# A change to a kernel

A Trainium2 kernel in raw Bass. Each change is traced through the code before it is run; then its result is given, and at the end why.

## The inputs

From the reference program:

~~~python
D_MODEL = 1024
BATCH = 1
SEQ = 256
DEPTH = 2
GRID_W = 64
CTX_LEN = 256
N_MLSTM_HEADS = 4
MLSTM_HEAD_DIM = 64
MLSTM_WIDTH = N_MLSTM_HEADS * MLSTM_HEAD_DIM
MLSTM_CHUNK = 64
N_DIFF_HEADS = 4
DIFF_QK_DIM = 64
DIFF_V_DIM = 2 * DIFF_QK_DIM
DIFF_WIDTH = N_DIFF_HEADS * DIFF_V_DIM
Q_BLOCK = 128
ROPE_BASE = 10000.0
CONV_WIDTH = 256
CONV_KERNEL = 31
MIX_WIDTH = MLSTM_WIDTH + DIFF_WIDTH + CONV_WIDTH
IN_SPLITS = (MLSTM_WIDTH, MLSTM_WIDTH, MLSTM_WIDTH, MLSTM_WIDTH, 4 * N_MLSTM_HEADS,
             2 * N_DIFF_HEADS * DIFF_QK_DIM, 2 * N_DIFF_HEADS * DIFF_QK_DIM, DIFF_WIDTH,
             2 * CONV_WIDTH)
D_IN = sum(IN_SPLITS)
D_FF = 2816
N_EXPERTS = 8
TOP_K = 2
D_FF_EXPERT = 1408
EPS = 1e-6
M_INIT = -1e30
kernel_name = 'hymba_style_mlstm_diffattn_conformer_moe_dit'
F32 = jnp.float32
~~~

The reference program's inputs, by name, type and shape:

~~~text
x: float32 [1, 256, 1024]
c: float32 [1, 1024]
ctx: float32 [1, 256, 1024]
c_ctx: float32 [1024]
w_mod: float32 [2, 1024, 6144]
b_mod: float32 [2, 6144]
g_norm1: float32 [2, 1024]
w_in: float32 [2, 1024, 3088]
b_gates: float32 [2, 16]
g_mlstm: float32 [2, 256]
lambda_q1: float32 [2, 64]
lambda_k1: float32 [2, 64]
lambda_q2: float32 [2, 64]
lambda_k2: float32 [2, 64]
g_subln: float32 [2, 128]
w_dw: float32 [2, 31, 256]
b_dw: float32 [2, 256]
g_conv_ln: float32 [2, 256]
b_conv_ln: float32 [2, 256]
w_out: float32 [2, 1024, 1024]
g_norm2: float32 [2, 1024]
w_ffn_gate: float32 [1, 1024, 2816]
w_ffn_up: float32 [1, 1024, 2816]
w_ffn_down: float32 [1, 2816, 1024]
w_router: float32 [1, 1024, 8]
b_router: float32 [1, 8]
w_exp_gate: float32 [1, 8, 1024, 1408]
w_exp_up: float32 [1, 8, 1024, 1408]
w_exp_down: float32 [1, 8, 1408, 1024]
g_final: float32 [1024]
~~~

## The kernel

This version passes the check below. Parts that the changes do not touch are left out, as marked.

~~~python
import math
from contextlib import ExitStack
import numpy as np
import concourse.bass as bass
from concourse import mybir
F32 = mybir.dt.float32
ALU = mybir.AluOpType
ACT = mybir.ActivationFunctionType
AX_X = mybir.AxisListType.X
P = 128
D = 1024
KD = D // P
SEQ = 256
CTX = 256
T = CTX + SEQ
NB = T // P
DEPTH = 2
NH = 4
DH = 64
# ... lines 20 to 26 left out
NE = 8
FE = 1408
ET = FE // P
EPS = 1e-6
NEG = -1e30
CHUNK = 256
SLOT = KD * CHUNK
RING = 8
# ... lines 35 to 40 stand in the diff
          "ak1": 1808, "av0": 2064, "av1": 2320, "ca": 2576, "cg": 2832}
GATE_COL = 1024
def fields(sizes):
    at, out = 0, {}
    for name, n in sizes:
        out[name] = (at, n)
# ... lines 47 to 53 stand in the diff
                        ("g_final", KD), ("w_router", KD * NE), ("b_router", NE)])
def sequence_block(direction, block):
    return block if direction == 0 else [1, 0, 3, 2][block]
# ... lines 57 to 69 left out
        self.plan, self.handle, self.name, self.count = plan, handle, name, 0
    def tick(self, key):
        self.count += 1
        self.plan[self.name, key] = self.count
        return self.handle, 1
    def at(self, key):
        return self.handle, self.plan[self.name, key] if self.plan.get("complete") else 1
def build(nc, A, plan):
    with ExitStack() as ctx:
        def sb(name, shape):
            return ctx.enter_context(nc.sbuf_tensor("sb_" + name, shape, F32))
        def signal(name):
            return Signal(plan, ctx.enter_context(nc.semaphore(name)), name)
        def semaphore(name):
            return ctx.enter_context(nc.semaphore(name))
        X = sb("X", [P, KD, T])
        H = sb("H", [P, KD * T])
        arena = sb("arena", [P, ET * ESLOT])
        con = sb("con", [P, NCONST])
        small = sb("small", [P, NSMALL])
        rstd = sb("rstd", [P, T])
        modc = sb("modc", [P, DEPTH, 48, 2])
        gain = sb("gain", [P, DEPTH, 2, KD, 2])
        cond = sb("cond", [P, KD, 2])
        kq = sb("kq", [P, NB, T])
        rows_n = sb("rows_n", [P, 6, T])
        cols = sb("cols", [P, 2, NB, 64])
        tiny = sb("tiny", [P, 512])
        ps = ctx.enter_context(nc.psum_tensor("ps", [P, 8, 512], F32))
# ... lines 99 to 101 left out
        h2 = H[:, 0:KD * SEQ].rearrange("p (k t) -> p k t", k=KD)
        comb = H[:, KD * SEQ:2 * KD * SEQ].rearrange("p (e t) -> p e t", e=NE)
        ring = arena[:, 0:RING * SLOT].rearrange("p (s n) -> p s n", s=RING)
        experts = arena[:, :].rearrange("p (f n) -> p f n", f=ET)
# ... lines 106 to 109 left out
        def take(n):
            top[0] += n
            return work[:, top[0] - n:top[0]]
        mq = take(2 * T).rearrange("p (m t) -> p m t", m=2)
        mk = take(2 * T).rearrange("p (m t) -> p m t", m=2)
# ... lines 115 to 121 stand in the diff
        cy = take(2 * T)
        w_gates = cy[:, 0:KD * GATE_ROWS].rearrange("p (k n) -> p k n", k=KD)
        cy = cy.rearrange("p (m t) -> p m t", m=2)
        tap = take(T)
# ... lines 126 to 131 left out
        row_a, row_em = kq[0:64, 0, :], kq[0:64, 1, :]
        row_b, row_m = kq[0:64, 2, :], kq[0:64, 3, :]
        W = scratch.rearrange("p (u b t) -> p u b t", u=2, b=NB)
        prob = scratch[:, 0:4 * T].rearrange("p (u c t) -> p u c t", u=2, c=2)
# ... lines 136 to 145 stand in the diff
        def par(name, l=None):
            t = field(small, SMALL, name)
            return t if l is None else t.rearrange("p (l n) -> p l n", l=DEPTH)[:, l]
        ident, ones = field(con, CONST, "ident"), field(con, CONST, "ones")
        mask = [field(con, CONST, "mask_f"), field(con, CONST, "mask_b")]
        cos, sin = field(con, CONST, "cos"), field(con, CONST, "sin")
        reset = field(con, CONST, "reset")[0:64, :]
        pick = field(con, CONST, "pick").rearrange("p (i n) -> p i n", i=2 * NH)[0:64]
        order = field(con, CONST, "order")
        eps, one = field(con, CONST, "eps"), field(con, CONST, "one")
        lam = tiny[:, 0:8].rearrange("p (l n) -> p l n", l=DEPTH)
        rs = tiny[:, 8:32].rearrange("p (u n) -> p u n", u=2)
# ... lines 158 to 164 stand in the diff
        sem_con = semaphore("constants_loaded")
        sem_x = semaphore("tokens_loaded")
        sem_gw = [semaphore(f"gate_weights_loaded_{l}") for l in range(DEPTH)]
        sem_slot = [semaphore(f"ring_slot_loaded_{s}") for s in range(RING)]
        sem_exp = [semaphore(f"expert_tile_loaded_{f}") for f in range(ET)]
        sem_out = semaphore("output_stored")
        pe_done = signal("pe_done")
        act_drained = signal("act_drained")
        dve_drained = signal("dve_drained")
        act_done = signal("act_done")
        dve_done = signal("dve_done")
        pool_done = signal("pool_done")
# ... lines 177 to 184 stand in the diff
            chunks += [("in", l, n) for n in IN_ORDER]
            if l == 0:
                chunks += [("mod", 1, i) for i in range(MOD_CHUNKS)]
            chunks += [("out", l, i) for i in range(D // CHUNK)]
# ... lines 189 to 204 left out
        def _(sp):
            sp.dma_start(small[:, :], A["small"]).then_inc(sem_small, 16)
            for n, (kind, l, i) in enumerate(chunks):
                if n == 4:
                    sp.dma_start(con[:, :], A["con"]).then_inc(sem_con, 16)
                    sp.dma_start(X[:, :, :], A["x"].rearrange("p (k t) -> p k t", k=KD)).then_inc(sem_x, 16)
                if kind == "in" and i == IN_ORDER[0]:
                    if l > 0:
                        sp.wait_ge(*pe_done.at(("cvar", l - 1)))
                        sp.wait_ge(*dve_done.at(("cn", l - 1)))
                        sp.wait_ge(*act_done.at(("mix_conv", l - 1)))
                    sp.dma_start(w_gates, A["gates"][l].rearrange("p (k n) -> p k n", k=KD)).then_inc(sem_gw[l], 16)
                if n >= RING:
                    sp.wait_ge(*pe_done.at(last_product(chunks[n - RING])))
# ... lines 219 to 227 left out
                else:
                    src = A["down"][i[0], i[1]]
                    width = min(KD, FT - KD * i[1]) * CHUNK
                sp.dma_start(ring[:, n % RING, 0:width], src[:, 0:width]).then_inc(sem_slot[n % RING], 16)
# ... lines 232 to 241 stand in the diff
            sp.wait_ge(sem_out, 16)
        @block.tensor
        def _(pe):
            opened = []
            def open_bank(key):
                n = len(opened)
                if n >= NBANK:
                    last = opened[n - NBANK]
                    drainer = act_drained if ("act_drained", last) in plan else dve_drained
                    pe.wait_ge(*drainer.at(last))
                opened.append(key)
                plan["bank", key] = n % NBANK
                return ps[:, n % NBANK, :]
# ... lines 255 to 257 left out
                return ring[:, n % RING, :].rearrange("p (k n) -> p k n", k=KD)
            def modulation(l, i):
# ... lines 260 to 273 stand in the diff
                    pe.wait_ge(sem_con, 16)
                for half in range(2):
# ... lines 276 to 280 left out
                ins.then_inc(*pe_done.tick(("ssq", l, which)))
            def project(l):
# ... lines 283 to 287 left out
                ins.then_inc(*pe_done.tick(("gates", l)))
# ... lines 289 to 305 left out
            filler = {0: [(1, i) for i in range(MOD_CHUNKS)], 1: []}
            def fill(l, n):
                for _ in range(n):
                    if filler[l]:
                        modulation(*filler[l].pop(0))
            def mlstm(l):
# ... lines 312 to 317 left out
                def products(h):
                    r0, m = DH * (h % 2), h // 2
                    for s in range(NB):
                        a = max(low(l), CTX if s >= 2 else 0)
                        o = open_bank(("kq", l, h, s))
                        pe.matmul(o[:, a:T], mk[r0:r0 + DH, m, s * P:(s + 1) * P], mq[r0:r0 + DH, m, a:T],
                                  start=True, stop=True).then_inc(*pe_done.tick(("kq", l, h, s)))
                    for d in range(2):
                        row = d * NH + h
                        for s in range(NB):
                            j = sequence_block(d, s)
                            o = open_bank(("dec", l, h, d, s))
                            for a, b in block_pairs(d, s, l):
# ... lines 331 to 336 left out
                                for x, y in spans:
                                    ins = pe.matmul(o[:, x * P:y * P], pick[:, row, :],
                                                    rows_n[0:64, j, x * P:y * P], start=True, stop=True)
                            ins.then_inc(*pe_done.tick(("dec", l, h, d, s)))
                def sums(h):
# ... lines 342 to 351 stand in the diff
                for h in range(NH):
                    products(h)
                    fill(l, 2)
                    if h == 0:
                        pe.wait_ge(*act_drained.at(("mv", l, NB - 1)))
                        pe.wait_ge(*pool_done.at(("pads", l)))
                    sums(h)
                pe.wait_ge(*dve_done.at(("hn", l)))
                for m in range(2):
# ... lines 361 to 364 left out
                    ins.then_inc(*pe_done.tick(("hT", l, m)))
# ... lines 366 to 434 left out
            def dense():
# ... lines 436 to 446 left out
                for i in range(D // CHUNK):
                    o = [open_bank(("ffn", 2 * i + m)) for m in range(2)]
                    for j in range(3):
                        w = loaded(("down", 0, (i, j)))
                        for m in range(2):
# ... lines 452 to 454 left out
                            if j == 2 and m == 0:
                                ins.then_inc(*pe_done.tick(("ffn", 2 * i)))
                        if j < 2:
                            ins.then_inc(*pe_done.tick(("down", 0, (i, j))))
                    ins.then_inc(*pe_done.tick(("ffn", 2 * i + 1)))
            def router():
                pe.wait_ge(*act_done.at(("h", 1, 1)))
                o = open_bank("logits")
                w = par("w_router").rearrange("p (k e) -> p k e", k=KD)
                for b in range(2):
                    for k in range(KD):
# ... lines 466 to 513 stand in the diff
                norm(l, 0)
                project(l)
                mlstm(l)
# ... lines 517 to 528 left out
            ins.then_inc(*pe_done.tick("final_ssq"))
        @block.scalar
        def _(act):
            f = nc.scalar.activation
            def full(key):
                act.wait_ge(*pe_done.at(key))
                return ps[:, plan.get(("bank", key), 0), :]
            def norm(l, which):
# ... lines 537 to 539 left out
                elif l == 0:
                    act.wait_ge(sem_con, 16)
                    act.wait_ge(sem_x, 16)
                else:
                    act.wait_ge(*dve_drained.at(("ffn", KD - 1)))
                for half in range(2):
                    k = slice(4 * half, 4 * half + 4)
                    f(sq[:, k, 0:T - lo], X[:, k, lo:T], ACT.Square).then_inc(*act_done.tick(("sq", l, which, half)))
                o = full(("ssq", l, which))
                f(rstd[:, 0:T - lo], o[:, 0:T - lo], ACT.Sqrt, scale=1.0 / D, bias=eps)\
                    .then_inc(*act_drained.tick(("ssq", l, which)))
                if which == 0:
                    act.wait_ge(*dve_done.at(("modc", l)))
                dst = h2 if lo else hT
                for k in range(KD):
                    act.wait_ge(*dve_done.at(("xn", l, which, k)))
                    for s in range(lo // CTX, 2):
                        a = s * SEQ - lo
# ... lines 558 to 563 stand in the diff
                f(gate_raw[0:R, :], o[0:R, :], ACT.Identity, bias=par("b_gates")[0:R, l:l + 1])\
                    .then_inc(*act_drained.tick(("gates", l)))
                act.wait_ge(*act_drained.at(("gates", l)))
# ... lines 567 to 570 left out
                f(gate_ls[0:R, :], gate_ls[0:R, :], ACT.Ln, bias=one[0:R, :]).then_inc(*act_done.tick(("gln", l)))
                for name in IN_ORDER:
                    if name == "mv":
                        for b in range(NB):
                            o = full((name, l, b))
                            f(vm[:, b, :, 0:DH], o[:, 0:MW].rearrange("p (h v) -> p h v", h=NH), ACT.Copy)\
                                .then_inc(*act_drained.tick((name, l, b)))
                        act.wait_ge(*dve_done.at(("row_m", l)))
# ... lines 579 to 603 left out
            def mlstm(l):
                lo = low(l)
                for h in range(NH):
                    for s in range(NB):
                        a = max(lo, CTX if s >= 2 else 0)
                        o = full(("kq", l, h, s))
                        if h and s == 0:
                            act.wait_ge(*dve_done.at(("w", l, h - 1, 1, NB - 1)))
                        f(kq[:, s, a:T], o[:, a:T], ACT.Copy).then_inc(*act_drained.tick(("kq", l, h, s)))
                    for d in range(2):
                        col = 32 * d + h
                        if h:
                            act.wait_ge(*pe_done.at(("pv", l, h - 1, d)))
                        elif d == 0:
                            act.wait_ge(*dve_drained.at(("cols", l)))
                        for s in range(NB):
                            o = full(("dec", l, h, d, s))
                            for a, b in block_pairs(d, s, l):
# ... lines 622 to 627 stand in the diff
            def attention(l):
                lo = low(l)
                units = [(h, t) for h in range(NH) for t in range(lo // P, NB)]
                scale = DH ** -0.5
                for n in range(len(units) + 2):
                    if n < len(units):
                        h, t = units[n]
                        nk = CTX if t < 2 else T
                        if n == 0:
                            act.wait_ge(*pe_done.at(("pv", l, NH - 1, 1)))
                        if n >= 2:
                            act.wait_ge(*pe_done.at(("aT", l) + units[n - 2]))
                        for c in range(2):
                            o = full(("s", l, h, t, c))
# ... lines 642 to 647 stand in the diff
                        o = full(("aT", l, h, t))
                        if n >= 3:
                            act.wait_ge(*pe_done.at(("o", l) + units[n - 3]))
                        f(probT[:, (n - 1) % 2, 0:nk // P, :], o[:, 0:nk].rearrange("p (b q) -> p b q", q=P), ACT.Copy)\
                            .then_inc(*act_drained.tick(("aT", l, h, t)))
                    if n >= 2:
# ... lines 654 to 659 stand in the diff
                for h in range(NH):
                    o = full(("osum", l, h))
                    if h:
                        act.wait_ge(*dve_done.at(("on", l, h - 1)))
                    f(rstd[:, lo:T], o[:, lo:T], ACT.Sqrt, scale=1.0 / DV, bias=eps)\
                        .then_inc(*act_drained.tick(("osum", l, h)))
            def conv_norm(l):
                lo = low(l)
                act.wait_ge(*dve_drained.at(("cmean", l)))
                f(kq[:, 0:2, lo:T], cy[:, :, lo:T], ACT.Square).then_inc(*act_done.tick(("csq", l)))
                o = full(("cvar", l))
                act.wait_ge(*dve_done.at(("on", l, NH - 1)))
                f(rstd[:, lo:T], o[:, lo:T], ACT.Sqrt, scale=1.0 / CW, bias=eps).then_inc(*act_drained.tick(("cvar", l)))
                act.wait_ge(*dve_done.at(("cn", l)))
                act.wait_ge(*pe_done.at(("hT", l, 1)))
# ... lines 675 to 677 left out
                ins.then_inc(*act_done.tick(("mix_conv", l)))
            def dense():
                for i in range(FT):
# ... lines 681 to 700 stand in the diff
            ins.then_inc(*act_done.tick("lamexp"))
            for l in range(DEPTH):
                norm(l, 0)
# ... lines 704 to 706 left out
                conv_norm(l)
                norm(l, 1)
                if l == 0:
# ... lines 710 to 718 stand in the diff
            f(rstd[:, 0:SEQ], ps[:, 0, 0:SEQ], ACT.Sqrt, scale=1.0 / D, bias=eps).then_inc(*act_done.tick("final_std"))
        @block.vector
        def _(dve):
            v = nc.vector
            def full(key):
                dve.wait_ge(*pe_done.at(key))
                return ps[:, plan.get(("bank", key), 0), :]
            def settled(ins, key):
# ... lines 727 to 733 stand in the diff
                for which, g in ((0, "g1"), (1, "g2")):
                    at = 24 * which + KD
                    ins = v.scalar_tensor_tensor(gain[:, l, which], modc[:, l, at:at + KD, :], 1.0,
                                                 par(g, l).unsqueeze(2).to_broadcast([P, KD, 2]), ALU.add, ALU.mult)
                ins.then_inc(*dve_done.tick(("modc", l)))
            def norm(l, which):
                lo = low(l) if which else 0
                dve.wait_ge(*act_drained.at(("ssq", l, which)))
                settled(v.reciprocal(rstd[:, 0:T - lo], rstd[:, 0:T - lo]), ("rstd", l, which))
                dve.wait_ge(*pe_done.at(("ssq", l, which)))
                for k in range(KD):
                    v.tensor_tensor(sq[:, k, 0:T - lo], X[:, k, lo:T], rstd[:, 0:T - lo], ALU.mult)\
                        .then_inc(*dve_done.tick(("xn", l, which, k)))
# ... lines 747 to 852 left out
            def attention(l):
# ... lines 854 to 864 left out
                def combine(n):
# ... lines 866 to 909 left out
            def dense():
                for i in range(FT):
                    o = full(("up", i))
                    dve.wait_ge(*act_drained.at(("gate", i)))
                    v.tensor_tensor(U[:, i, :], U[:, i, :], o, ALU.mult).then_inc(*dve_drained.tick(("up", i)))
            def router():
# ... lines 916 to 921 left out
                v.tensor_tensor(rt[:, 0], rt[:, 0], wide(r1[:, 0]), ALU.subtract).then_inc(*dve_drained.tick("logits"))
# ... lines 923 to 926 left out
                for i in range(2):
                    settled(v.tensor_reduce(r1[:, 2 + i], rt[:, 2], AX_X, ALU.max), ("top", i))
                    settled(v.tensor_tensor(rt[:, 3], rt[:, 2], wide(r1[:, 2 + i]), ALU.is_ge), ("is_top", i))
                    settled(v.tensor_tensor(rt[:, 3], rt[:, 3], ordb, ALU.mult), ("rank", i))
                    settled(v.tensor_reduce(r1[:, 4], rt[:, 3], AX_X, ALU.max), ("first", i))
# ... lines 932 to 979 stand in the diff
            q = par("lam").rearrange("p (l a d) -> p l a d", l=DEPTH, a=4)
            pr = lprod[:, 256:512].rearrange("p (a d) -> p a d", a=2 * DEPTH)
# ... lines 982 to 993 left out
            for l in range(DEPTH):
# ... lines 995 to 1006 left out
                if l == 0:
                    dense()
                    residual(0, "ffn", 40, lambda m: ("ffn", m))
                    dve.wait_ge(*dve_drained.at(("ffn", KD - 1)))
# ... lines 1011 to 1017 left out
            ins.then_inc(*dve_done.tick("final"))
        @block.gpsimd
        def _(pool):
            g = nc.gpsimd
            for l in range(DEPTH):
                s0 = low(l) // CTX
# ... lines 1024 to 1029 stand in the diff
                    w = par("w_dw", l).rearrange("p (m j) -> p m j", m=2)[:, m]
                    y = cy[:, m, :].rearrange("p (s t) -> p s t", s=2)[:, s0:2]
                    for j in range(TAPS):
                        u = upad[:, m, s0:2, j:j + SEQ]
# ... lines 1034 to 1044 left out
def constants():
    con = np.zeros((P, NCONST), np.float32)
    def put(name, value):
        a, n = CONST[name]
        con[:value.shape[0], a:a + n] = value.reshape(value.shape[0], n)
# ... lines 1050 to 1060 left out
    put("sin", (np.where(half[:, None] == 0, -1.0, 1.0) * np.sin(ang)).astype(np.float32))
    put("reset", np.broadcast_to((np.arange(T) % P != 0).astype(np.float32), (P, T)))
    pick = np.zeros((P, 2 * NH, P), np.float32)
# ... lines 1064 to 1069 stand in the diff
    return con
def column_chunks(w, width):
    return w.reshape(KD, P, -1, width).transpose(2, 1, 0, 3).reshape(-1, P, KD * width)
# ... lines 1073 to 1075 left out
def lay_out(i):
    small = np.zeros((P, NSMALL), np.float32)
    def put(name, value):
        a, n = SMALL[name]
        small[:value.shape[0], a:a + n] = value.reshape(value.shape[0], n)
# ... lines 1081 to 1117 left out
def kernel(**inputs):
# ... lines 1119 to 1122 left out
    for complete in (False, True):
        nc = _bacc.Bacc("TRN2", target_bir_lowering=False, num_devices=1)
        A = {n: nc.dram_tensor(n, a.shape, F32, kind="ExternalInput").ap() for n, a in arrays.items()}
        A["out_0"] = nc.dram_tensor("out_0", (P, KD * SEQ), F32, kind="ExternalOutput").ap()
# ... lines 1127 to 1131 left out
~~~

## The check

Each version is built for the chip and then run in the instruction-level simulator with its race detector on. The run must end, and the outputs must be finite and agree with the reference within bounds. A version can fail by a data race, a semaphore race, a deadlock, NaN or inf, wrong values, a read of memory that it has not written, or a refusal by the build. The simulator fills memory that was never written with NaN and refuses most reads of bytes that still belong to an earlier tile. The race detector takes semaphore waits and drains, with what follows from them, as order. Queue order serves between TensorE's matmuls and transposes, except in the row-tile case below; on another engine it does not order a compute instruction's write after an earlier compute instruction's read, whatever the distance. It also counts as data races, when nothing orders them, two engines on one PSUM bank and 32-partition quadrant, reads included; two matmuls from different row tiles of one tiling mode into one bank and quadrant; and two Pool instructions in which different Q7 cores both read or both write the same 16 partitions, the cores being counted from each operand's start partition. A wait on an engine's compute instruction covers its earlier compute instructions. Most reads of SBUF or PSUM bytes last written under another tensor's name are refused, padding included.

## Change 1, to the kernel above

~~~diff
--- before.py
+++ after.py
@@ -35,6 +35,8 @@
 ESLOT = 3 * KD * P
 NBANK = 7
 MOD_CHUNKS = 6 * D // CHUNK
+VCOLS = 96
+VPAD = VCOLS - (DH + 1)
 GATE_ROWS = 100
 IN_ORDER = ["mk", "mq", "mv", "ak0", "ak1", "aq0", "aq1", "av0", "av1", "cg", "ca", "mo"]
 IN_COL = {"mq": 0, "mk": 256, "mv": 512, "mo": 768, "aq0": 1040, "aq1": 1296, "ak0": 1552,
@@ -47,7 +49,7 @@
         at += n
     return out, at
 CONST, NCONST = fields([("ident", P), ("ones", P), ("mask_f", P), ("mask_b", P), ("cos", SEQ), ("sin", SEQ),
-                        ("reset", T), ("pick", NH * 2 * P), ("order", NE), ("eps", 1), ("one", 1)])
+                        ("reset", T), ("pick", NH * 2 * P), ("before", P), ("slots", P), ("order", NE), ("eps", 1), ("one", 1)])
 SMALL, NSMALL = fields([("c", 2 * KD), ("b_mod", DEPTH * 48), ("g1", DEPTH * KD), ("g2", DEPTH * KD),
                         ("b_gates", DEPTH), ("g_mlstm", DEPTH * 2), ("lam", DEPTH * 4 * DH), ("g_sub", DEPTH),
                         ("w_dw", DEPTH * 2 * TAPS), ("b_dw", DEPTH * 2), ("g_ln", DEPTH * 2), ("b_ln", DEPTH * 2),
@@ -115,7 +117,8 @@
         mo = take(2 * T).rearrange("p (m t) -> p m t", m=2)
         aq = take(4 * T).rearrange("p (m t) -> p m t", m=4)
         ak = take(4 * T).rearrange("p (m t) -> p m t", m=4)
-        vm = take(NB * NH * (DH + 1)).rearrange("p (b h v) -> p b h v", b=NB, h=NH)
+        vm_all = take(NB * NH * (DH + 1) + VPAD)
+        vm = vm_all[:, 0:NB * NH * (DH + 1)].rearrange("p (b h v) -> p b h v", b=NB, h=NH)
         va = take(NB * NH * DV).rearrange("p (b n) -> p b n", b=NB)
         upad = take(2 * 2 * (SEQ + 2 * PAD)).rearrange("p (m s t) -> p m s t", m=2, s=2)
         assert top[0] >= FT * T
@@ -136,10 +139,16 @@
         probT = scratch[:, 4 * T:6 * T].rearrange("p (u b q) -> p u b q", u=2, b=NB)
         osq = scratch[:, 0:4 * T].rearrange("p (h t) -> p h t", h=NH)
         hsq = kq[:, 0:2, :].rearrange("p a t -> p (a t)")
-        ehid = rows_n[:, 0:2, :].rearrange("p a t -> p (a t)").rearrange("p (u t) -> p u t", u=4)
-        esilu = rows_n[:, 2:4, :].rearrange("p a t -> p (a t)").rearrange("p (u t) -> p u t", u=4)
-        zeros = rows_n[:, 4, :]
-        combT = rows_n[0:64, 5, 0:SEQ]
+        modrow = rows_n[64:66, :, :].rearrange("p a t -> p (a t)").rearrange("p (u n) -> p u n", n=CHUNK)
+        ehid = rows_n[:, 0, :].rearrange("p (u t) -> p u t", u=4)
+        esilu = rows_n[:, 1, :].rearrange("p (u t) -> p u t", u=4)
+        h_tok = H[:, KD * SEQ:2 * KD * SEQ].rearrange("p (b n) -> p b n", b=2)
+        h_slot = H[:, 0:KD * P].rearrange("p (k n) -> p k n", k=KD)
+        y_slot = H[:, KD * P:2 * KD * P]
+        to_slot = kq[:, 0, 0:2 * P].rearrange("p (b n) -> p b n", b=2)
+        shares = kq[:, 1, 0:2 * P].rearrange("p (b n) -> p b n", b=2)
+        from_slot = kq[:, 2, 0:2 * P]
+        PASSES = SEQ // P
         def field(t, table, name):
             a, n = table[name]
             return t[:, a:a + n]
@@ -158,7 +167,9 @@
         den = tiny[:, 32:64].rearrange("p (a b) -> p a b", a=2 * NH)
         stat = tiny[:, 64:128].rearrange("p (a n) -> p a n", a=4)
         rt = tiny[:, 128:256].rearrange("p (a b e) -> p a b e", a=8, b=2)
-        rc = tiny[:, 256:384].rearrange("p (b r) -> p b r", b=2)
+        slot_no = tiny[:, 256:256 + 2 * (PASSES * NE + 1)].rearrange("p (i b) -> p i b", b=2)
+        share = tiny[:, 300:300 + 2 * (PASSES * NE + 1)].rearrange("p (i b) -> p i b", b=2)
+        trips = tiny[:, 344:345].bitcast(mybir.dt.int32)
         r1 = tiny[:, 384:400].rearrange("p (a b) -> p a b", a=8)
         lprod = tiny[:, 0:512]
         sem_small = semaphore("parameters_loaded")
@@ -177,8 +188,18 @@
         gu_full = semaphore("gate_up_full")
         silu_done = semaphore("silu_done")
         glu_done = semaphore("glu_done")
-        hidden_ready = semaphore("hidden_ready")
         down_done = semaphore("down_done")
+        slots_built = semaphore("slots_built")
+        gathered = semaphore("gathered")
+        h_act = semaphore("h_slot_act")
+        h_dve = semaphore("h_slot_dve")
+        shares_built = semaphore("shares_built")
+        shares_turned = semaphore("shares_turned")
+        from_slot_ready = semaphore("from_slot_ready")
+        y_act = semaphore("y_slot_act")
+        y_dve = semaphore("y_slot_dve")
+        scattered = semaphore("scattered")
+        x_added = semaphore("x_added")
         block = ctx.enter_context(nc.Block())
         chunks = [("mod", 0, i) for i in range(MOD_CHUNKS)]
         for l in range(DEPTH):
@@ -232,10 +253,12 @@
             sp.wait_ge(*act_done.at(("h", 1, 1)))
             for f in range(ET):
                 sp.dma_start(experts[:, f, :], A["experts"][0, f]).then_inc(sem_exp[f], 16)
-            with sp.Fori(1, NE) as e:
+            sp.wait_ge(*dve_done.at("trips"))
+            n = sp.value_load(trips[0:1, :], min_val=NE, max_val=PASSES * NE)
+            with sp.Fori(1, n) as i:
                 for f in range(ET):
-                    sp.wait_ge(down_done, e * ET + (f + 1 - ET))
-                    sp.dma_start(experts[:, f, :], A["experts"][bass.ds(e, 1), f].rearrange("a p n -> (a p) n"))\
+                    sp.wait_ge(down_done, i * ET + (f + 1))
+                    sp.dma_start(experts[:, f, :], A["experts"][bass.ds(i & (NE - 1), 1), f].rearrange("a p n -> (a p) n"))\
                       .then_inc(sem_exp[f], 16)
             sp.wait_ge(*dve_done.at("final"))
             sp.dma_start(A["out_0"].rearrange("p (k t) -> p k t", k=KD), h2).then_inc(sem_out, 16)
@@ -260,14 +283,24 @@
                 w = loaded(("mod", l, i))
                 if i == 0 and l == 0:
                     pe.wait_ge(*act_done.at("cond"))
+                o = open_bank(("mod", l, i))
+                for k in range(KD):
+                    ins = pe.matmul(o[0:2, 0:CHUNK], cond[:, k, :], w[:, k, :], start=(k == 0), stop=(k == KD - 1))
+                ins.then_inc(*pe_done.tick(("mod", l, i)))
+                if i:
+                    turn_modulation(l, i - 1)
+                if i == MOD_CHUNKS - 1:
+                    turn_modulation(l, i)
+            def turn_modulation(l, i):
+                pe.wait_ge(*act_drained.at(("mod", l, i)))
                 if i == 0 and l > 0:
                     pe.wait_ge(*dve_done.at(("modc", l - 1)))
+                if i == 0 and l == 0:
+                    pe.wait_ge(sem_con, 16)
                 for m in range(2):
                     at = 2 * (2 * i + m)
-                    for k in range(KD):
-                        ins = pe.matmul(ps[:, 7, at:at + 2], w[:, k, m * P:(m + 1) * P], cond[:, k, :],
-                                        start=(k == 0), stop=(k == KD - 1))
-                ins.then_inc(*pe_done.tick(("mod", l, i)))
+                    ins = pe.transpose(ps[:, 7, at:at + 2], modrow[:, i % 12, m * P:(m + 1) * P], ident[64:66, 64:66])
+                ins.then_inc(*pe_done.tick(("modT", l, i)))
             def norm(l, which):
                 lo = low(l) if which else 0
                 if l == 0:
@@ -342,10 +375,12 @@
                     for d in range(2):
                         pe.wait_ge(*dve_done.at(("w", l, h, d, NB - 1)))
                         o = open_bank(("pv", l, h, d)).rearrange("p (b c) -> p b c", b=NB)
+                        vflat = vm_all
                         for t in range(low(l) // P, NB):
                             src = [s for s in range(NB) if sequence_block(d, s) <= sequence_block(d, t)]
                             for s in src:
-                                ins = pe.matmul(o[:, t, 0:DH + 1], W[:, d, s, t * P:(t + 1) * P], vm[:, s, h, :],
+                                at = (s * NH + h) * (DH + 1)
+                                ins = pe.matmul(o[:, t, 0:VCOLS], W[:, d, s, t * P:(t + 1) * P], vflat[:, at:at + VCOLS],
                                                 start=(s == src[0]), stop=(s == src[-1]))
                         ins.then_inc(*pe_done.tick(("pv", l, h, d)))
                 pe.wait_ge(*act_drained.at(("mq", l, 1)))
@@ -466,48 +501,82 @@
                         ins = pe.matmul(o[:, b * NE:(b + 1) * NE], h2[:, k, b * P:(b + 1) * P], w[:, k, :],
                                         start=(k == 0), stop=(k == KD - 1))
                 ins.then_inc(*pe_done.tick("logits"))
-                pe.wait_ge(*dve_done.at("combine"))
-                o = open_bank("combT")
+                for k in range(KD):
+                    o = open_bank(("h_tok", k))
+                    for b in range(2):
+                        ins = pe.transpose(o[:, b * P:(b + 1) * P], h2[:, k, b * P:(b + 1) * P], ident)
+                    ins.then_inc(*pe_done.tick(("h_tok", k)))
+                pe.wait_ge(*dve_done.at("chosen"))
+                o = open_bank("rank")
+                before = field(con, CONST, "before")
+                pe.matmul(o[:, 0:NE], before, rt[:, 6, 0], start=True, stop=True)
+                pe.matmul(o[:, NE:2 * NE], before, rt[:, 6, 1], start=True, stop=False)
+                pe.matmul(o[:, NE:2 * NE], ones, rt[:, 6, 0], start=False, stop=True)
                 for b in range(2):
-                    ins = pe.transpose(o[0:64, b * P:(b + 1) * P], rc[:, b, :], ident)
-                ins.then_inc(*pe_done.tick("combT"))
-                pe.wait_ge(*dve_drained.at("combT"))
-                for e in range(0, NE, 2):
-                    o = open_bank(("comb", e))
-                    for i in range(2):
-                        ins = pe.matmul(o[:, i * SEQ:(i + 1) * SEQ], pick[:, e + i, :], combT, start=True, stop=True)
-                    ins.then_inc(*pe_done.tick(("comb", e)))
+                    ins = pe.matmul(o[:, 2 * NE:3 * NE], ones, rt[:, 6, b], start=(b == 0), stop=(b == 1))
+                ins.then_inc(*pe_done.tick("rank"))
             def moe():
-                pe.wait_ge(*dve_drained.at(("comb", NE - 2)))
-                for b in range(4):
-                    pe.matmul(ps[:, 4 + b, :], zeros[:, 0:P], zeros, start=True, stop=False, skip_group_check=True)
-                def expert(e, first):
+                pe.wait_ge(*dve_done.at("moe_start"))
+                pe.wait_ge(*act_drained.at(("h_tok", KD - 1)))
+                n = pe.value_load(trips[0:1, :], min_val=NE, max_val=PASSES * NE)
+                pe.sem_inc(down_done, ET)
+                pe.sem_inc(shares_turned, 1)
+                def gather(count):
+                    pe.wait_ge(slots_built, count)
+                    for k in range(KD):
+                        for b in range(2):
+                            ins = pe.matmul(ps[:, 4 + k // 4, (k % 4) * P:(k % 4 + 1) * P], h_tok[:, b, k * P:(k + 1) * P],
+                                            to_slot[:, b, :], start=(b == 0), stop=(b == 1))
+                    ins.then_inc(gathered, 1)
+                def scatter(i):
+                    pe.wait_ge(from_slot_ready, i + 1)
+                    for q in range(4):
+                        pe.wait_ge(x_added, i * 4 + (q + 1))
+                        for m in range(2):
+                            ins = pe.matmul(ps[:, 6 + q % 2, m * SEQ:(m + 1) * SEQ], y_slot[:, (2 * q + m) * P:(2 * q + m + 1) * P],
+                                            from_slot, start=True, stop=True)
+                        ins.then_inc(scattered, 1)
+                gather(1)
+                with pe.Fori(0, n) as i:
                     def down(f):
-                        pe.wait_ge(hidden_ready, f + 1 if first else e * ET + (f + 1))
-                        wd = experts[:, f, 2 * KD * P:3 * KD * P]
-                        for m in range(KD):
-                            ins = pe.matmul(ps[:, 4 + m // 2, (m % 2) * SEQ:(m % 2 + 1) * SEQ], wd[:, m * P:(m + 1) * P],
-                                            ehid[:, f % 4, :], start=False, stop=False, skip_group_check=True)
+                        pe.wait_ge(glu_done, i * ET + (ET + f + 1))
+                        if f == 0:
+                            pe.wait_ge(y_act, i + 1)
+                            pe.wait_ge(y_dve, i + 1)
+                        for m in range(2):
+                            at = 2 * KD * P + m * 512
+                            ins = pe.matmul(ps[:, m, :], ehid[:, f % 4, :], experts[:, f, at:at + 512],
+                                            start=(f == 0), stop=(f == ET - 1))
                         ins.then_inc(down_done, 1)
                     for f in range(ET):
-                        pe.wait_ge(sem_exp[f], 16 if first else e * 16 + 16)
-                        if f >= 4:
-                            pe.wait_ge(glu_done, f - 3 if first else e * ET + (f - 3))
-                        elif not first:
-                            last = max(x for x in range(ET) if x % 4 == f)
-                            pe.wait_ge(glu_done, e * ET + (last + 1 - ET))
-                        for i in range(2):
-                            w = experts[:, f, i * KD * P:(i + 1) * KD * P].rearrange("p (k n) -> p k n", k=KD)
+                        pe.wait_ge(sem_exp[f], i * 16 + 16)
+                        if f == 0:
+                            pe.wait_ge(h_act, i + 1)
+                            pe.wait_ge(h_dve, i + 1)
+                        last = f - 4 + ET if f >= 4 else max(x for x in range(ET) if x % 4 == f)
+                        pe.wait_ge(glu_done, i * ET + (last + 1))
+                        for a in range(2):
+                            w = experts[:, f, a * KD * P:(a + 1) * KD * P].rearrange("p (k n) -> p k n", k=KD)
+                            at = (f % 2) * 2 * P + a * P
                             for k in range(KD):
-                                ins = pe.matmul(ps[:, f % 4, i * SEQ:(i + 1) * SEQ], w[:, k, :], h2[:, k, :],
+                                ins = pe.matmul(ps[:, 2 + (f % 4) // 2, at:at + P], w[:, k, :], h_slot[:, k, :],
                                                 start=(k == 0), stop=(k == KD - 1))
                         ins.then_inc(gu_full, 1)
                         if f:
                             down(f - 1)
+                        if f == 2:
+                            scatter(i)
+                        if f == 5:
+                            pe.wait_ge(shares_built, i + 1)
+                            for b in range(2):
+                                ins = pe.transpose(ps[:, 4, b * P:(b + 1) * P], shares[:, b, :], ident)
+                            ins.then_inc(shares_turned, 1)
+                    pe.wait_ge(from_slot_ready, i + 2)
+                    gather(i + 2)
                     down(ET - 1)
-                expert(0, True)
-                with pe.Fori(1, NE) as e:
-                    expert(e, False)
+                pe.wait_ge(y_act, n + 1)
+                pe.wait_ge(y_dve, n + 1)
+                scatter(n)
             for i in range(MOD_CHUNKS):
                 modulation(0, i)
             for l in range(DEPTH):
@@ -558,6 +627,14 @@
                         ins = f(dst[:, k, a:a + SEQ], sq[:, k, a:a + SEQ], ACT.Identity,
                                 scale=gain[:, l, which, k, s:s + 1], bias=modc[:, l, 24 * which + k, s:s + 1])
                 ins.then_inc(*act_done.tick(("h", l, which)))
+            filler = {0: [(1, i) for i in range(MOD_CHUNKS)], 1: []}
+            def modulation_rows(l, i):
+                o = full(("mod", l, i))
+                f(modrow[:, i % 12, :], o[0:2, 0:CHUNK], ACT.Copy).then_inc(*act_drained.tick(("mod", l, i)))
+            def fill(l, n):
+                for _ in range(n):
+                    if filler[l]:
+                        modulation_rows(*filler[l].pop(0))
             def project(l):
                 lo, R = low(l), GATE_ROWS
                 o = full(("gates", l))
@@ -622,6 +699,7 @@
                                 ins = f(W[:, d, s, a * P:b * P], o[:, a * P:b * P], ACT.Exp,
                                         bias=cols[:, 0, s, col:col + 1])
                             ins.then_inc(*act_drained.tick(("dec", l, h, d, s)))
+                    fill(l, 2)
                 act.wait_ge(*dve_done.at(("hvar", l)))
                 g = (NB - lo // P) * NH
                 f(stat[:, 2, 0:g], stat[:, 1, 0:g], ACT.Sqrt, scale=1.0 / DH, bias=eps).then_inc(*act_done.tick(("hstd", l)))
@@ -642,6 +720,7 @@
                             act.wait_ge(*dve_done.at(("smax", l, h, t, c)))
                             f(prob[:, n % 2, c, 0:nk], o[:, 0:nk], ACT.Exp, scale=scale, bias=rs[:, n % 2, 2 + c:3 + c],
                               accum_out=rs[:, n % 2, 4 + c:5 + c]).then_inc(*act_drained.tick(("s", l, h, t, c)))
+                    fill(l, 1)
                     if 1 <= n <= len(units):
                         h, t = units[n - 1]
                         nk = CTX if t < 2 else T
@@ -654,6 +733,7 @@
                         h, t = units[n - 2]
                         o = full(("o", l, h, t))
                         f(mix[:, 2 + h, t * P:(t + 1) * P], o[:, 0:P], ACT.Copy).then_inc(*act_drained.tick(("o", l, h, t)))
+                fill(l, MOD_CHUNKS)
                 for h in range(NH):
                     act.wait_ge(*act_drained.at(("o", l, h, NB - 1)))
                     f(osq[:, h, lo:T], mix[:, 2 + h, lo:T], ACT.Square).then_inc(*act_done.tick(("osq", l, h)))
@@ -681,20 +761,27 @@
                     o = full(("gate", i))
                     f(U[:, i, :], o, ACT.Silu).then_inc(*act_drained.tick(("gate", i)))
             def moe():
-                def expert(e, first):
+                act.wait_ge(*dve_done.at("moe_start"))
+                n = act.value_load(trips[0:1, :], min_val=NE, max_val=PASSES * NE)
+                act.sem_inc(y_act, 1)
+                def take_input(count):
+                    act.wait_ge(gathered, count)
+                    f(h_slot[:, 0:4, :], ps[:, 4, :].rearrange("p (k n) -> p k n", k=4), ACT.Copy).then_inc(h_act, 1)
+                take_input(1)
+                with act.Fori(0, n) as i:
                     for t in range(ET):
-                        act.wait_ge(gu_full, t + 1 if first else e * ET + (t + 1))
-                        if t >= 4:
-                            act.wait_ge(glu_done, t - 3 if first else e * ET + (t - 3))
-                        elif not first:
-                            last = max(x for x in range(ET) if x % 4 == t)
-                            act.wait_ge(glu_done, e * ET + (last + 1 - ET))
-                        f(esilu[:, t % 4, :], ps[:, t % 4, 0:SEQ], ACT.Silu).then_inc(silu_done, 1)
-                expert(0, True)
-                with act.Fori(1, NE) as e:
-                    expert(e, False)
+                        act.wait_ge(gu_full, i * ET + (t + 1))
+                        last = t - 4 + ET if t >= 4 else max(x for x in range(ET) if x % 4 == t)
+                        act.wait_ge(glu_done, i * ET + (last + 1))
+                        at = (t % 2) * 2 * P
+                        f(esilu[:, t % 4, :], ps[:, 2 + (t % 4) // 2, at:at + P], ACT.Silu).then_inc(silu_done, 1)
+                    take_input(i + 2)
+                    act.wait_ge(down_done, i * ET + 2 * ET)
+                    f(y_slot[:, 0:512], ps[:, 0, :], ACT.Copy).then_inc(y_act, 1)
             act.wait_ge(sem_small, 16)
             f(cond[:, :, :], par("c").rearrange("p (k s) -> p k s", k=KD), ACT.Silu).then_inc(*act_done.tick("cond"))
+            for i in range(MOD_CHUNKS):
+                modulation_rows(0, i)
             act.wait_ge(*dve_done.at("lamdot"))
             for l in range(DEPTH):
                 ins = f(lam[:, l, 0:2], lam[:, l, 2:4], ACT.Exp)
@@ -710,9 +797,12 @@
                     dense()
             act.wait_ge(*dve_drained.at("logits"))
             f(rt[:, 1], rt[:, 0], ACT.Exp).then_inc(*act_done.tick("router_exp"))
+            for k in range(KD):
+                o = full(("h_tok", k))
+                f(h_tok[:, :, k * P:(k + 1) * P], o[:, 0:2 * P].rearrange("p (b n) -> p b n", b=2), ACT.Copy)\
+                    .then_inc(*act_drained.tick(("h_tok", k)))
             moe()
             act.wait_ge(*dve_done.at("x_final"))
-            act.wait_ge(down_done, NE * ET)
             f(experts[:, 0, 0:KD * SEQ].rearrange("p (k t) -> p k t", k=KD), X[:, :, CTX:T], ACT.Square)\
                 .then_inc(*act_done.tick("final_sq"))
             act.wait_ge(*pe_done.at("final_ssq"))
@@ -727,7 +817,7 @@
                 ins.then_inc(*dve_done.tick(key))
                 dve.wait_ge(*dve_done.at(key))
             def modulation(l):
-                dve.wait_ge(*pe_done.at(("mod", l, MOD_CHUNKS - 1)))
+                dve.wait_ge(*pe_done.at(("modT", l, MOD_CHUNKS - 1)))
                 b = par("b_mod", l).unsqueeze(2).to_broadcast([P, 48, 2])
                 settled(v.tensor_tensor(modc[:, l], ps[:, 7, 0:96].rearrange("p (m s) -> p m s", s=2), b, ALU.add),
                         ("modv", l))
@@ -932,48 +1022,88 @@
                     settled(v.tensor_tensor(rt[:, 4 + i], rt[:, 3], wide(r1[:, 4]), ALU.is_equal), ("chosen", i))
                     if i == 0:
                         settled(v.scalar_tensor_tensor(rt[:, 2], rt[:, 4], -2.0, rt[:, 2], ALU.mult, ALU.add), "out")
+                settled(v.tensor_tensor(rt[:, 6], rt[:, 4], rt[:, 5], ALU.add), "chosen")
                 settled(v.tensor_tensor(r1[:, 5], r1[:, 2], r1[:, 3], ALU.add), "topsum")
                 settled(v.reciprocal(r1[:, 5], r1[:, 5]), "rtopsum")
                 for i in range(2):
                     settled(v.tensor_tensor(r1[:, 6 + i], r1[:, 2 + i], r1[:, 5], ALU.mult), ("share", i))
                     settled(v.tensor_tensor(rt[:, 4 + i], rt[:, 4 + i], wide(r1[:, 6 + i]), ALU.mult), ("shares", i))
-                settled(v.memset(rc, 0.0), "rc0")
-                for i in range(2):
-                    ins = v.tensor_tensor(rc[:, :, 32 * i:32 * i + 4], rt[:, 4, :, 4 * i:4 * i + 4],
-                                          rt[:, 5, :, 4 * i:4 * i + 4], ALU.add)
-                ins.then_inc(*dve_done.tick("combine"))
-                o = full("combT")
-                v.memset(zeros, 0.0)
-                v.tensor_copy(combT, o[0:64, 0:SEQ]).then_inc(*dve_drained.tick("combT"))
-                for e in range(0, NE, 2):
-                    o = full(("comb", e))
-                    v.tensor_copy(comb[:, e:e + 2, :], o.rearrange("p (e t) -> p e t", e=2))\
-                        .then_inc(*dve_drained.tick(("comb", e)))
-                dve.wait_ge(*dve_drained.at(("comb", NE - 2)))
+                v.memset(slot_no, -1.0)
+                settled(v.memset(share, 0.0), "slots0")
+                by_expert = "p b e -> p e b"
+                for r in range(PASSES):
+                    ins = v.tensor_tensor(share[:, r * NE:(r + 1) * NE, :], rt[:, 4].rearrange(by_expert),
+                                          rt[:, 5].rearrange(by_expert), ALU.add)
+                o = full("rank")
+                rank = o[:, 0:2 * NE].rearrange("p (b e) -> p b e", b=2)
+                settled(v.tensor_scalar(rt[:, 7], rank, 1.0, None, ALU.add), "rank1")
+                settled(v.tensor_tensor(rt[:, 7], rt[:, 7], rt[:, 6], ALU.mult), "rank_chosen")
+                for r in range(PASSES):
+                    ins = v.tensor_scalar(slot_no[:, r * NE:(r + 1) * NE, :], rt[:, 7].rearrange(by_expert),
+                                          -1.0 - r * P, None, ALU.add)
+                settled(v.tensor_reduce(r1[:, 4, 0:1], o[:, 2 * NE:3 * NE], AX_X, ALU.max), "most")
+                settled(v.tensor_scalar(r1[:, 4, 0:1], r1[:, 4, 0:1], P + 0.5, float(NE), ALU.is_gt, ALU.mult), "round2")
+                v.tensor_scalar(trips, r1[:, 4, 0:1], float(NE), None, ALU.add).then_inc(*dve_done.tick("trips"))
+                dve.wait_ge(*dve_done.at("trips"))
+                dve.wait_ge(*pe_done.at(("h_tok", KD - 1)))
+                v.memset(y_slot, 0.0)
+                v.memset(from_slot, 0.0).then_inc(*dve_done.tick("moe_start"))
+                dve.wait_ge(*dve_done.at("moe_start"))
+                dve.sem_inc(y_dve, 1)
+                dve.sem_inc(from_slot_ready, 1)
+                dve.sem_inc(glu_done, ET)
+                dve.sem_inc(x_added, 2)
             def moe():
-                def expert(e, first):
-                    def base(n):
-                        return n if first else e * ET + n
+                n = dve.value_load(trips[0:1, :], min_val=NE, max_val=PASSES * NE)
+                slots = field(con, CONST, "slots")
+                def column(table, i, b):
+                    return table[:, bass.ds(i, 1), b]
+                def build_slots(i, count):
+                    for b in range(2):
+                        ins = v.tensor_scalar(to_slot[:, b, :], slots, column(slot_no, i, b), None, ALU.is_equal)
+                    ins.then_inc(slots_built, 1)
+                def take_input(count):
+                    dve.wait_ge(gathered, count)
+                    v.tensor_copy(h_slot[:, 4:8, :], ps[:, 5, :].rearrange("p (k n) -> p k n", k=4)).then_inc(h_dve, 1)
+                def add_output(i):
+                    for q in range(4):
+                        dve.wait_ge(scattered, i * 4 + (q + 1))
+                        for m in range(2):
+                            k = 2 * q + m
+                            ins = v.scalar_tensor_tensor(X[:, k, CTX:T], ps[:, 6 + q % 2, m * SEQ:(m + 1) * SEQ],
+                                                         modc[:, 1, 40 + k, 1:2], X[:, k, CTX:T], ALU.mult, ALU.add)
+                        ins.then_inc(x_added, 1)
+                build_slots(0, 1)
+                take_input(1)
+                with dve.Fori(0, n) as i:
                     for t in range(ET):
-                        if t >= 4:
-                            dve.wait_ge(down_done, base(t - 3))
-                        elif not first:
-                            last = max(x for x in range(ET) if x % 4 == t)
-                            dve.wait_ge(down_done, e * ET + (last + 1 - ET))
-                        dve.wait_ge(silu_done, base(t + 1))
-                        v.tensor_tensor(ehid[:, t % 4, :], esilu[:, t % 4, :], ps[:, t % 4, SEQ:2 * SEQ], ALU.mult)\
+                        last = t - 4 + ET if t >= 4 else max(x for x in range(ET) if x % 4 == t)
+                        dve.wait_ge(down_done, i * ET + (last + 1))
+                        dve.wait_ge(silu_done, i * ET + (t + 1))
+                        at = (t % 2) * 2 * P + P
+                        v.tensor_tensor(ehid[:, t % 4, :], esilu[:, t % 4, :], ps[:, 2 + (t % 4) // 2, at:at + P], ALU.mult)\
                             .then_inc(glu_done, 1)
-                        dve.wait_ge(glu_done, base(t + 1))
-                        c = comb[:, 0, :] if first else comb[:, bass.ds(e, 1), :].rearrange("p a t -> p (a t)")
-                        v.tensor_tensor(ehid[:, t % 4, :], ehid[:, t % 4, :], c, ALU.mult).then_inc(hidden_ready, 1)
-                expert(0, True)
-                with dve.Fori(1, NE) as e:
-                    expert(e, False)
-                dve.wait_ge(down_done, NE * ET)
-                for m in range(KD):
-                    ins = v.scalar_tensor_tensor(X[:, m, CTX:T], ps[:, 4 + m // 2, (m % 2) * SEQ:(m % 2 + 1) * SEQ],
-                                                 modc[:, 1, 40 + m, 1:2], X[:, m, CTX:T], ALU.mult, ALU.add)
-                settled(ins, "x_final")
+                        if t == 1:
+                            dve.wait_ge(shares_turned, i + 1)
+                            for b in range(2):
+                                ins = v.tensor_scalar(shares[:, b, :], slots, column(slot_no, i, b), column(share, i, b),
+                                                      ALU.is_equal, ALU.mult)
+                            ins.then_inc(shares_built, 1)
+                        if t == 2:
+                            dve.wait_ge(x_added, i * 4 + 2)
+                            add_output(i)
+                        if t == 5:
+                            dve.wait_ge(shares_turned, i + 2)
+                            v.tensor_copy(from_slot, ps[:, 4, 0:2 * P]).then_inc(from_slot_ready, 1)
+                            dve.wait_ge(gathered, i + 1)
+                            build_slots(i + 1, i + 2)
+                    take_input(i + 2)
+                    dve.wait_ge(down_done, i * ET + 2 * ET)
+                    v.tensor_copy(y_slot[:, 512:1024], ps[:, 1, :]).then_inc(y_dve, 1)
+                dve.wait_ge(x_added, n * 4 + 2)
+                add_output(n)
+                dve.wait_ge(x_added, n * 4 + 6)
+                v.tensor_copy(r1[:, 4, 0:1], r1[:, 4, 1:2]).then_inc(*dve_done.tick("x_final"))
             def nlam(l):
                 return lam[:, l, 0:1]
             dve.wait_ge(sem_small, 16)
@@ -1024,6 +1154,7 @@
                 pool.wait_ge(*act_done.at(("h", l, 0)))
                 g.memset(upad[:, :, :, 0:PAD], 0.0)
                 g.memset(upad[:, :, :, PAD + SEQ:], 0.0)
+                g.memset(vm_all[:, NB * NH * (DH + 1):], 1.0)
                 g.memset(vm[:, :, :, DH:DH + 1], 1.0).then_inc(*pool_done.tick(("pads", l)))
                 for m in range(2):
                     pool.wait_ge(*dve_drained.at(("ca", l, m)))
@@ -1064,6 +1195,8 @@
     for r in range(2 * NH):
         pick[32 * (r // NH) + r % NH, r] = 1.0
     put("pick", pick)
+    put("before", (i[:, None] < i[None, :]).astype(np.float32))
+    put("slots", np.broadcast_to(i.astype(np.float32), (P, P)))
     put("order", np.broadcast_to(np.arange(NE, 0, -1).astype(np.float32), (P, NE)))
     put("eps", np.full((P, 1), EPS, np.float32))
     put("one", np.ones((P, 1), np.float32))
~~~

### Trace

1. Hunks in order.
- Constants: `VCOLS` = 96, `VPAD` = 31. `con` gains `before` and `slots`, 256 floats.
- `vm_all` is `vm` plus 31 columns.
- Views: `modrow` on `rows_n[64:66]`; `ehid`/`esilu` become 4x128; `h_tok`, `h_slot`, `y_slot` lie on H; `to_slot`, `shares`, `from_slot` lie on kq; `slot_no`, `share`, `trips` lie on tiny.
- Semaphores: `hidden_ready` goes and eleven come.
- SP: expert loads run to a loaded count n.
- PE: modulation goes through rows and transposes on bank 7; 96-column pv; router transposes and rank; moe with gather, scatter and down on banks 0-1, gate/up on banks 2-3, gather on 4-5, scatter on 6-7.
- ACT: `modulation_rows`, `fill`, `h_tok` copies, moe.
- DVE: slot tables, `trips`, moe.
- Pool: pad memset. Host: two constants.

2. Space. In floats per partition: X 4096, H 4096, arena 33792, con 2570+256 = 2826, small 880, rstd 512, modc 192, gain 64, cond 16, kq 2048, rows_n 3072, cols 512, tiny 512. The sum is 52618 floats = 210472 bytes. The limit the Trainium skill gives for SBUF after the descriptor scratch is about 208 KiB = 212992 bytes. It fits with about 2,300 bytes left.

3. Modulation. `o[0:2, 0:CHUNK]` comes from `cond[:, k, :]` (M=2) and `w[:, k, :]` (N=256). ACT copies it to `modrow[:, i % 12, :]`; 6*512/256 = 12 slots. Can slot 12 overwrite slot 0 before its transpose? ACT waits for mod 12, and PE issued turn 10 before mod 12's successor: mod 12 follows turns 0 to 10. Turn 0 is covered. The transpose reads 2 partitions at 64 with `ident[64:66, 64:66]`, same start, and output columns `at` to `at+2` match `modc`'s order. For l=0, turn 0 waits on `sem_con`, whose load is issued at chunk 4 without a ring wait. DVE now waits for `modT` 23. Closed.

4. Fillers. In mlstm, PE does `products(h)`, then mod 2h and 2h+1; ACT drains kq and dec of h, then two rows. PE's turn(2h) wait is met by ACT before it needs anything later from PE. The attention filler lines of PE are left out, so their pairing with ACT's `fill(l, 1)` is unseen.

5. pv width. The last start is (3*4+3)*65 = 975, and 975+96 = 1071 = 1040+31. Each t has 128 columns of the bank. Pool writes the pad before the `pads` tick that `sums(0)` follows, and the mv drain of the last block is waited for. No unwritten byte is read.

6. Router. `before[k,m] = k<m`, so the rank matmul counts earlier chosen tokens; block 1 adds all of block 0 through `ones`, with `start=False` directly after its own `start=True`. `slot_no` is rank - 128r for chosen entries and negative for others. `trips` = 8, or 16 when a count exceeds 128.5. Index n, up to 16, lies within 17 rows. `y_slot` overlays h2, and its memset waits for `("h_tok", KD - 1)`. Values and lifetimes hold.

7. Expert loads. Does trip 1 overwrite tile f early? `down_done` starts at 11; SP waits for 1*11+f+1, that is trip 0's down(f). For i=9 the wait is 99+f+1 and the expert index is 9 & 7 = 1. PE waits for 16i+16. Closed by that wait.

8. Gather, scatter and turned shares. Bank 4 is written by transposes at f=5, after `h_act >= i+1` at f=0, so ACT's read is over. `gather(i + 2)` waits for `from_slot_ready >= i+2`, so DVE's bank 4 read is over; bank 5 was read before `h_dve >= i+1`. Trip 0's `scatter` multiplies zeroed `y_slot` by zeroed `from_slot`. `from_slot` is rewritten at t=5, after `add_output(i)` has waited for scattered 4i+4. `x_added` ends at 2+4(n+1) = 4n+6, which the last wait asks for. Scatter q=2 waits for 3 at i=0, so bank 6's q=0 read has ended; at i=1, q=0 waits for 5, the old q=2 read. These are sound.

9. Down. Banks 0 and 1 are overwritten at down(0) after `y_act` and `y_dve` reach i+1, covering the last copies. The `ehid` slot of t waits for the down of t-4. The counts hold: t=4 gives last = 11, wait 11i+12, that is trip i's down(0) above the initial 11.

10. Gate/up banks. The old output was `ps[:, f % 4, ...]`, one bank per tile in flight. The new one is `ps[:, 2 + (f % 4) // 2, at:at + P]` with `at = (f % 2) * 2 * P + a * P`: f=0 uses bank 2 columns 0-255, f=1 bank 2 columns 256-511, f=2 and f=3 bank 3.
Does anything hold PE's f=1 write until bank 2's f=0 readers finish? Trip 0, f=0: PE ends with `gu_full` = 1. ACT then reads `ps[:, 2, 0:128]` for Silu after `gu_full >= 1`. PE at f=1 waits only for `sem_exp[1]` >= 16 and `glu_done >= i * ET + (last + 1)` with last = 9, so >= 10. The initial `glu_done` is 11, so this passes. PE writes bank 2 columns 256-511 with no order against ACT's read of columns 0-127. `down(0)`, which waits for `glu_done` >= 12, comes after the f=1 matmuls.

11. The same for the reading pair. ACT's Silu for t=1 needs `gu_full` >= 2 and `glu_done` >= 10. DVE's multiply for t=0 reads `ps[:, 2, 128:256]` after `silu_done` >= 1. Nothing orders ACT's t=1 read of bank 2 against DVE's t=0 read. A middle trip, i=4, f=3: the wait is for 44+8 = 52, tile 7 of trip 3, while tile 2 of this trip in bank 3 may still be in ACT. Last tiles: f=9 after f=8 in bank 2 waits for 11i+17, tile 5 of the trip, not tile 8.

12. Do different columns excuse it? The Trainium skill on PSUM says that any two engines on one bank and quadrant collide even at disjoint columns, reads against reads included, and asks for guarding by bank and quadrant. All these accesses span 128 partitions, so all four quadrants are shared. The check counts this as a data race.

13. End. The removed ACT wait on `down_done` before reusing `experts[:, 0]` is replaced by `x_final`, which follows the last scatter and so all PE reads. `x_final`'s copy reads `r1[:, 4, 1:2]`, written by the `first` reduction. Closed.

14. Weighing. Arithmetic, counts and buffer reuse hold where printed. The missing order on banks 2 and 3 exists on the first expert trip, between PE's tile 1 and ACT's tile 0, and again between ACT and DVE. No semaphore covers it on any schedule. The unseen attention filler is only an open point. The forecast is a data race by PSUM bank conflict in the new moe loop.

Verdict before the run: it fails with a data race (chance of passing: 6 in 100).

### Result

The version failed with a data race.

~~~text
PsumBankConflict: PSUM bank conflict (core 0): Activation READ(ps) and the earlier PE WRITE(ps) both use PSUM bank 2, partitions 0-31, and nothing orders them: the earlier instruction is PE instruction #2312 and engine Activation is only synchronized with PE instructions through #2301.
Prior Instruction I-3444 :  PE Matmult out=[dt.float32@ps_set+1408:[[4096, 128], [1, 128]]] in=[dt.float32@sb_H_set+256:[[4096, 128], [1, 128]], dt.float32@sb_arena_set+4352:[[33792, 128], [1, 128]]] start_tensor_calc=False stop_tensor_calc=False tile_size=(128, 128) tile_position=(0, 0) 
Current Instruction I-4753 : ACT Activation wait:S[glu_done]>=R[Activation_tmp_4750] out=[dt.float32@sb_rows_n_set+512:[[3072, 128], [1, 128]]] in=[dt.float32@ps_set+1024:[[4096, 128], [1, 128]], 0, 1, 0] func=ActivationFunctionType.Silu  update:S[silu_done]++1
~~~

## Trying a fix

Step 10 found it: `ps_set+1408` is bank 2, columns 384-511, tile 1's up product by PE; Activation's `ps_set+1024` read is tile 0's Silu. Step 11's reader pair shares the slip. Each tile needs its own bank, reused only after its multiply.

~~~diff
--- before.py
+++ after.py
@@ -554,11 +554,11 @@
                             pe.wait_ge(h_act, i + 1)
                             pe.wait_ge(h_dve, i + 1)
-                        last = f - 4 + ET if f >= 4 else max(x for x in range(ET) if x % 4 == f)
+                        last = f - 2 + ET if f >= 2 else max(x for x in range(ET) if x % 2 == f)
                         pe.wait_ge(glu_done, i * ET + (last + 1))
                         for a in range(2):
                             w = experts[:, f, a * KD * P:(a + 1) * KD * P].rearrange("p (k n) -> p k n", k=KD)
-                            at = (f % 2) * 2 * P + a * P
+                            at = a * P
                             for k in range(KD):
-                                ins = pe.matmul(ps[:, 2 + (f % 4) // 2, at:at + P], w[:, k, :], h_slot[:, k, :],
+                                ins = pe.matmul(ps[:, 2 + f % 2, at:at + P], w[:, k, :], h_slot[:, k, :],
                                                 start=(k == 0), stop=(k == KD - 1))
                         ins.then_inc(gu_full, 1)
@@ -774,6 +774,5 @@
                         last = t - 4 + ET if t >= 4 else max(x for x in range(ET) if x % 4 == t)
                         act.wait_ge(glu_done, i * ET + (last + 1))
-                        at = (t % 2) * 2 * P
-                        f(esilu[:, t % 4, :], ps[:, 2 + (t % 4) // 2, at:at + P], ACT.Silu).then_inc(silu_done, 1)
+                        f(esilu[:, t % 4, :], ps[:, 2 + t % 2, 0:P], ACT.Silu).then_inc(silu_done, 1)
                     take_input(i + 2)
                     act.wait_ge(down_done, i * ET + 2 * ET)
@@ -1081,6 +1080,5 @@
                         dve.wait_ge(down_done, i * ET + (last + 1))
                         dve.wait_ge(silu_done, i * ET + (t + 1))
-                        at = (t % 2) * 2 * P + P
-                        v.tensor_tensor(ehid[:, t % 4, :], esilu[:, t % 4, :], ps[:, 2 + (t % 4) // 2, at:at + P], ALU.mult)\
+                        v.tensor_tensor(ehid[:, t % 4, :], esilu[:, t % 4, :], ps[:, 2 + t % 2, P:2 * P], ALU.mult)\
                             .then_inc(glu_done, 1)
                         if t == 1:
~~~

Tiles alternate between banks 2 and 3, and PE waits for the multiply two tiles back, so every access to a bank is ordered through `glu_done`, `gu_full` and `silu_done`. Across trips tile 0 follows tile 10 in bank 2: last = 10, wait 11i+11, already met by `down(ET - 1)`. No cycle arises, since tile 2's multiply precedes `add_output`. The remaining risk is a later fault in the gather, scatter or closing code that this first stop hid. Chance of passing: 77 in 100.

The patched version passed the check.

The run confirms the cause and the alternating-bank patch as a whole; it does not test the three engines' hunks singly, and the patched version was not run on a chip. It cures the fault: tiles sharing a bank are now ordered. The alternating banks make that cure, and the changed PE wait adds no order. For f >= 2 its count, 11i+f+10, is the one that `down(f - 2)` has already waited for in the step before.

## Why change 1 failed

The deciding rule is that two engines on one bank and quadrant collide even at disjoint columns, reads included. It comes from the check and from the Trainium skill's PSUM page. The original kernel wrote `ps[:, f % 4, ...]`, a bank per tile, which made the f-4 wait sufficient. By the skill page a chip is harmed too: `PSUM_COLLISION`, with colliding reads mostly wrong.

The trace in hindsight. The trace's forecast was right. Step 10 decided it, and step 12 supplied the rule for disjoint columns. One example in step 11 is false: at i=4, f=3 tile 2 cannot still be in ACT. Before f=3, PE runs `scatter(i)` at f=2, whose q=2 waits for `x_added` 4i+3. DVE gives that count only in `add_output(i)`, after its multiply of tile 2, which itself follows ACT's Silu of tile 2. The pairs of tiles 0 and 1, and of tiles 8 and 9, have no such cover, so the forecast stands.

Step 11's further conflict, ACT's t=1 read against DVE's t=0 read in bank 2, is not named by the message. The patched version lacks it: those tiles use banks 3 and 2, and tile 2 is written only after tile 0's multiply.

Step 4 left the attention filler open, resting on left-out lines. The patched version passed with that filler unchanged, which settles it in the simulator only.

To carry over. When several in-flight tiles are packed into one PSUM bank, recompute the reuse wait per bank and quadrant, not per column range: any two accesses by different engines to one bank and quadrant, reads included, need an order.
